# A change to a kernel

A Trainium2 kernel in raw Bass. Each change is traced through the code before it is run; then its result is given, and at the end why.

## The inputs

From the reference program:

~~~python
D_MODEL = 1024
BATCH = 1
SEQ = 512
DEPTH = 2
N_A = DEPTH // 2
N_B = DEPTH - N_A
D_FF = 2816
NORM_EPS = 1e-6
RW_HEAD_DIM = 64
RW_HEADS = D_MODEL // RW_HEAD_DIM
LORA_DECAY = 64
LORA_ICLR = 64
LORA_GATE = 160
RW_GN_EPS = 64e-5
NSA_HEADS = 16
NSA_GROUPS = 4
HEADS_PER_GROUP = NSA_HEADS // NSA_GROUPS
HEAD_DIM = D_MODEL // NSA_HEADS
L_CMP = 32
D_CMP = 16
L_SEL = 64
N_SEL = 16
WINDOW = 512
CMP_HIDDEN = 256
Q_BLK = 32
ROPE_THETA = 10000.0
FORCE_SCORE = 1e6
NEG_INF = -1e30
kernel_name = 'rwkv7_nsa_yoco_macaron'
~~~

The reference program's inputs, by name, type and shape:

~~~text
x: float32 [1, 512, 1024]
norm_ffn1: float32 [2, 1024]
ffn1_w_gate: float32 [2, 1024, 2816]
ffn1_w_up: float32 [2, 1024, 2816]
ffn1_w_down: float32 [2, 2816, 1024]
norm_mix: float32 [2, 1024]
norm_ffn2: float32 [2, 1024]
ffn2_w_gate: float32 [2, 1024, 2816]
ffn2_w_up: float32 [2, 1024, 2816]
ffn2_w_down: float32 [2, 2816, 1024]
rw_mu: float32 [1, 6, 1024]
rw_w_rkv: float32 [1, 3, 1024, 1024]
rw_w0: float32 [1, 1024]
rw_w_lora_a: float32 [1, 1024, 64]
rw_w_lora_b: float32 [1, 64, 1024]
rw_a0: float32 [1, 1024]
rw_a_lora_a: float32 [1, 1024, 64]
rw_a_lora_b: float32 [1, 64, 1024]
rw_g_lora_a: float32 [1, 1024, 160]
rw_g_lora_b: float32 [1, 160, 1024]
rw_k_k: float32 [1, 1024]
rw_k_a: float32 [1, 1024]
rw_r_k: float32 [1, 16, 64]
rw_gn_w: float32 [1, 1024]
rw_gn_b: float32 [1, 1024]
rw_w_o: float32 [1, 1024, 1024]
kv_norm: float32 [1024]
kv_w: float32 [1024, 1536]
kv_k_norm: float32 [3, 64]
cmp_pos_k: float32 [32, 64]
cmp_k_w1: float32 [2048, 256]
cmp_k_w2: float32 [256, 64]
cmp_pos_v: float32 [32, 64]
cmp_v_w1: float32 [2048, 256]
cmp_v_w2: float32 [256, 64]
nsa_w_q: float32 [1, 1024, 1072]
nsa_q_norm: float32 [1, 64]
nsa_w_o: float32 [1, 1024, 1024]
~~~

## The kernel

This version passes the check below. Parts that the changes do not touch are left out, as marked.

~~~python
from contextlib import ExitStack
import numpy as np
import concourse.bass as bass
from concourse import mybir
ALU = mybir.AluOpType
ACT = mybir.ActivationFunctionType
AX = mybir.AxisListType
F32 = mybir.dt.float32
F32R = mybir.dt.float32r
P = 128
T = 512
D = 1024
ND = D // P
# ... lines 14 to 23 left out
class Core:
    def __init__(self, nc, ctx, ins, consts):
        self.nc, self.ins, self.consts = nc, ins, consts
        sb = lambda name, shape, dt=F32: ctx.enter_context(nc.sbuf_tensor(name, shape, dt))
        self.x = sb("x_res", [P, ND, T])
        self.ones = sb("ones", [P, P])
# ... lines 30 to 36 left out
        self.rows = n
# ... lines 38 to 50 left out
    core.whi = sb("w_hi", [P, SLOTS, KMAX, P], F32R)
    core.wlo = sb("w_lo", [P, SLOTS, KMAX, P], F32R)
def open_stage(core, ctx, tag, names):
    nc = core.nc
    s = {n: nc.alloc_semaphore(f"{n}_{tag}") for n in names}
    sb = lambda name, shape, dt=F32: ctx.enter_context(nc.sbuf_tensor(f"{name}_{tag}", shape, dt))
# ... lines 57 to 80 left out
def load_unit(sp, s, core, slot, count, source, cols=None):
# ... lines 82 to 84 left out
def split_unit(dve, s, core, slot, rounds, count, k, m=P, cols=None):
# ... lines 86 to 105 left out
    def __init__(self, core, ctx, tag, wide=(), narrow=(), early=(), over_ring=(), over_h=(), kept=None):
        self.core, self.nc, self.ctx, self.tag = core, core.nc, ctx, tag
# ... lines 108 to 125 left out
        self.bank = ctx.enter_context(self.nc.psum_tensor(f"bank_{tag}", [P, 8, T], F32))
# ... lines 127 to 140 left out
    def cols(self, u):
        m = self.units[u].shape[2]
        return slice(P - m, P) if u in self.right else slice(0, m)
# ... lines 144 to 152 left out
        self.region, self.core, self.gain, self.ready, self.shared = region, region.core, gain, ready, shared
# ... lines 154 to 157 left out
        self.rows = ND * sum(n.gain is not None for n in region.norms)
        self.sums = sum(not n.shared for n in region.norms)
        region.norms.append(self)
    def scalar_tile(self, act, d):
        core, s, A = self.core, self.s, self.core.nc.scalar.activation
# ... lines 163 to 180 left out
        core, s = self.core, self.s
# ... lines 182 to 214 left out
        self.region, self.core = region, region.core
# ... lines 216 to 219 left out
        self.rows, self.sums = NF * len(region.halves), ND * len(self.groups) * len(region.halves)
        region.halves.append(self)
        self.gate = w_gate.rearrange("(k p) f -> p k f", p=P)
# ... lines 223 to 234 left out
        core, ring, unit = self.core, self.region.ring, self.base
# ... lines 236 to 254 left out
        core, s, region, V = self.core, self.s, self.region, self.core.nc.vector
        ring, bank = region.ring, region.bank
# ... lines 257 to 265 left out
                    V.tensor_tensor(region.gsc[:, j], bank[:, j], region.rstd[:], ALU.mult).then_inc(s["gate"], 1)
# ... lines 267 to 285 left out
        core, s, region = self.core, self.s, self.region
        ring, bank, ahi, alo = region.ring, region.bank, region.ahi, region.alo
# ... lines 288 to 339 left out
        s, region, A = self.s, self.region, self.core.nc.scalar.activation
# ... lines 341 to 382 left out
    tiles = [("r", d) for d in range(ND)]
# ... lines 384 to 388 left out
class Mix:
    def __init__(self, region, tag, rkv, lora, h, extra, one_mu):
        core, ins = region.core, region.core.ins
        self.region, self.core, self.rkv, self.lora, self.h, self.one_mu = region, core, rkv, lora, h, one_mu
        self.s = region.signals(tag, MIX_SEMS)
        self.tiles = mix_tiles()
        wide = [ins["rw_w_rkv"][0, c].rearrange("(k p) e -> p k e", p=P) for c in range(3)]
        narrow = {"lw": ins["rw_w_lora_a"][0], "la": ins["rw_a_lora_a"][0], "lg": ins["rw_g_lora_a"][0]}
        sources, self.units, right = [], [], []
# ... lines 398 to 428 left out
        core = self.core
        core.nc.vector.scalar_tensor_tensor(out=self.h[:, d, 1:T + 1], in0=core.x[:, d], scalar=core.vec("norm_mix", 0)[:, d:d + 1],
                                            in1=self.region.rstd[:], op0=ALU.mult, op1=ALU.mult).then_inc(self.s["h"], 1)
# ... lines 432 to 434 left out
        at = self.core.row["rw_mu"] + self.column(m)
        self.core.nc.vector.scalar_tensor_tensor(out=self.slot(m), in0=self.h[:, d, 0:T], scalar=self.core.vecs[:, at:at + 1], in1=self.slot(m),
                                                 op0=ALU.mult, op1=ALU.add).then_inc(self.s["mix32"], 1)
# ... lines 438 to 464 left out
    def part_tile(self, act, m):
# ... lines 466 to 469 left out
        self.core.nc.scalar.activation(self.slot(m), self.h[:, d, 1:T + 1], ACT.Copy,
                                       scale=self.one_mu[:, self.column(m):self.column(m) + 1]).then_inc(s["tmp"], 1)
# ... lines 472 to 475 left out
    def scalar(self, act):
        s, region, A = self.s, self.region, self.core.nc.scalar.activation
# ... lines 478 to 486 left out
        for u, (name, j) in enumerate(self.units):
# ... lines 488 to 501 left out
            else:
                act.wait_ge(s["pad"], 1)
                cols = region.cols(self.base + u)
# ... lines 505 to 507 left out
        for turn in range(2):
# ... lines 509 to 543 left out
C = 64
NC_ = T // C
NT = T // P
KAPPA = float(np.exp(-0.5))
LEVELS = (1, 2, 4, 8, 16, 32)
LN_SCALE = 2.0 ** 16
W0H, A0H, KK, HKA, OKA, RK, GNW, GNB = range(8)
A0, A1, KB, TB, DB, EB, P0, P1 = range(8)
READY = 3
PART = ND - 1
def recurrence(core, tag, rkv, lora, yhi, ylo, ring_at):
    nc, ins = core.nc, core.ins
    with ExitStack() as ctx:
        s, sb, ps = open_stage(core, ctx, tag, list(PAIR_EVENTS) + ["consts", "pv", "zeroed", "whole", "filled"])
        def at(eng, p, name, k):
            if 0 <= p < ND:
                eng.wait_ge(s[name], p * PAIR_EVENTS[name] + k)
# ... lines 561 to 569 left out
        pv = sb("pv", [P, ND, 8])
        wab, gb = sb("wab", [P, P]), sb("gb", [P, 2, P])
        ctr, qs = sb("ctr", [P, NC_]), sb("qs", [P, NC_])
# ... lines 573 to 576 left out
        ar = [sb(f"ar{n}", [P, NT, 2, P]) for n in range(2)]
        bt, kt = row("bt"), row("kt")
        vtok = [sb(f"vtok{n}", [P, NT, P]) for n in range(2)]
        ktok = sb("ktok", [P, NT, P])
# ... lines 581 to 584 left out
        r, k, v, sg, cum, ce = (row(n) for n in ("r", "k", "v", "sg", "cum", "ce"))
# ... lines 586 to 589 left out
        ta, sqk, kk0, kf, a1 = (row(n) for n in ("ta", "sqk", "kk0", "kf", "a1"))
# ... lines 591 to 594 left out
        cc, tw = cum, sg
        eex, ep, em = ce, sg, cc
        inv, kp = sqk, kf
        kk, beta = kk0, a1
        bl, kl = sb("bl", [P, 2, NT, 3, C]), sb("kl", [P, 2, NT, 2, C])
        yt, xt = (sb(n, [P, 2, NT, C]) for n in ("yt", "xt"))
        blocks = sb("blocks", [P, len(LEVELS), 2, NT, C])
        au = [sb(f"au{h}", [P, NT, P]) for h in range(2)]
        rp, ft, zq, st = row("rp"), sb("ft", [P, NC_, C]), sb("zq", [P, NC_, C]), sb("st", [P, NC_, C])
        ysb, sqy = [core.sq[:, 0], row("ysb1")[:], row("ysb2")[:]], [core.sq[:, 1], row("sqy")[:]]
        rs = sqy
        yn = row("yn")
        bank = ps("bank", [P, 8, T])
        block = ctx.enter_context(nc.Block())
        def tiles(view):
            return view.rearrange("p (t c) -> p t c", t=NT)
        def half(b):
            return slice(C * b, C * b + C)
        def cols(t):
            return slice(t * C, (t + 1) * C)
        def by_parity(view):
            return view.rearrange("p (t b c) -> p b t c", b=2, c=C)
        def parity_banks(banks, span):
            return bank[:, banks, span].rearrange("p b (t c) -> p b t c", c=C)
        quarters = [(b, h) for b in range(2) for h in range(2)]
        LAST = len(LEVELS)
        LAST = len(LEVELS)
        def side(h, b, t, level):
            return half(b ^ t % 2 if level == LAST else b ^ h * (level % 2))
        def place(h, t):
            return 2 * (t // 2) + h
        crossed = [(t, h, b) for u in range(0, NT, 2) for h in range(2) for b in range(2) for t in (u, u + 1)]
        HALF = slice(0, NT * C)
        @block.sync
        def _(sp):
            rows = lambda c, p: rkv[c].rearrange("(e p) t -> e p t", p=P)[p]
            def load(p):
# ... lines 632 to 651 left out
                sp.dma_start(v[:], rows(2, p)).then_inc(s["lv"], 16)
# ... lines 653 to 657 left out
        def _(pe):
            mm = nc.tensor.matmul
            def rates(p):
                at(pe, p, "wab", 32)
                at(pe, p - 1, "aw", 1)
# ... lines 663 to 669 stand in the diff
                if n == 0:
                    at(pe, p, "gbl", 32)
                    at(pe, p, "ta", 1)
                m = mm(bank[:, P1], gb[:, n], lora["lg"][:, n], start=(n == 0), stop=(n == 1))
# ... lines 674 to 681 stand in the diff
                    m = mm(bank[:, TB, t * P:(t + 1) * P], v[:, t * P:(t + 1) * P], center[:], start=True, stop=True)
                m.then_inc(s["vturn"], 1)
            def bonus(p):
# ... lines 685 to 701 stand in the diff
                    for b, h in quarters:
# ... lines 703 to 708 stand in the diff
                for t in range(NT):
                    for b, h in quarters:
                        m = mm(bank[half(b), P0 + h, t * P:(t + 1) * P], kt[half(h), t * P + C * b:t * P + C * b + C], A[half(h), t, :, half(b)],
                               start=True, stop=True)
                m.then_inc(s["score"], 1)
            def variance(p, b):
                if 0 <= p < ND:
                    at(pe, p, "sqy", 1)
                    if b == P0:
# ... lines 718 to 748 stand in the diff
                            m = nc.tensor.transpose(bank[:, TB, at0:at0 + P], a, core.ident[:])
                        else:
                            for b in range(2):
                                m = mm(bank[side(0, b, t, LAST), TB, at0:at0 + P], a[:, half(b)], core.ident[:], start=True, stop=True)
# ... lines 753 to 757 left out
            def lak_v(p):
                at(pe, p, "kl", 2)
                for t, h, b in crossed:
                    m = mm(bank[side(h, b, t, LAST), P0 + t % 2, cols(place(h, t))], kl[half(b), h, t, 0], vtok[p % 2][half(b), t, half(h)],
                           start=True, stop=True)
                m.then_inc(s["lakv"], 1)
            def solve(p):
                at(pe, p, "xt", 1)
                at(pe, p, "tok", 1)
                at(pe, p, "aw", 1)
                for t, h, b in crossed:
# ... lines 769 to 797 stand in the diff
            def chain(p, c):
                if not 0 <= p < ND:
                    return
# ... lines 801 to 806 stand in the diff
                    m = mm(bank[half(h), KB, cols(c)], ft[half(h), c], zq[half(h), 0] if c == 1 else st[half(h), c], start=True, stop=True)
                m.then_inc(s["chain"], 1)
            def carried(p, chunks):
                if not 0 <= p < ND:
# ... lines 811 to 816 stand in the diff
                for c in chunks:
                    for h in range(2):
                        m = mm(bank[half(h), EB, cols(c)], zq[half(h), 0] if c == 1 else st[half(h), c], rp[half(h), c * C:(c + 1) * C],
# ... lines 820 to 822 left out
            def output_part(p, u):
                at(pe, p, "pair", 1)
                mm(bank[:, A0 + u], ohi[:, u, p], yhi[:, p], start=(p == 0), stop=False)
# ... lines 826 to 871 stand in the diff
            at(pe, last, "rp", 1)
            at(pe, last, "f", 1)
            pe.wait_ge(s["whole"], 2 * 2)
# ... lines 875 to 885 left out
                output_part(p, 0)
                output_part(p, 1)
        @block.scalar
# ... lines 889 to 911 stand in the diff
                at(act, p - 5, "gated", 1)
                A(gsb[p % 5][:], bank[:, P1], ACT.Copy).then_inc(s["gsb"], 1)
            def logs(p):
                at(act, p, "clip", 1)
                A(inv[:], sqk[:], ACT.Ln, scale=LN_SCALE).then_inc(s["lnk"], 1)
            def logs_of_output(p, b):
                if 0 <= p < ND:
                    at(act, p, "var", 1)
                    A(rs[p % 2], bank[:, b], ACT.Ln, scale=1.0 / C, bias=core.eps[:, 1:2]).then_inc(s["lny"], 1)
            def roots(p):
                at(act, p, "lnk", 1)
                A(inv[:], inv[:], ACT.Exp, scale=-0.5, bias=half_log[:, 0:1]).then_inc(s["inv"], 1)
            def roots_of_output(p):
# ... lines 925 to 940 stand in the diff
                A(line(vtok[p % 2][:]), bank[:, TB], ACT.Copy).then_inc(s["vtok"], 1)
            def turned(p, n):
                at(act, p, "turn", n + 1)
                if n == 0:
                    A(aw[:, :, :, 0], bank[:, TB].rearrange("p (n u c) -> p n u c", n=2, c=C), ACT.Copy).then_inc(s["tok"], 1)
                else:
                    A(bl[:, :, :, 2] if n == 1 else ktok[:].rearrange("p t (h c) -> p h t c", h=2),
                      bank[:, TB].rearrange("p (t h c) -> p h t c", t=NT, h=2), ACT.Copy).then_inc(s["tok"], 1)
            def lak_v(p):
                at(act, p, "lakv", 1)
                A(aw[:, :, :, 1], parity_banks(slice(P0, P1 + 1), HALF), ACT.Copy).then_inc(s["aw"], 1)
            def turned_product(p, level):
                at(act, p, "yt_mm", level)
                A(yt[:].rearrange("p h t c -> p h (t c)"), bank[:, DB:EB + 1, HALF], ACT.Copy).then_inc(s["yt"], 1)
            def solved(p):
                at(act, p, "au_mm", 1)
                A(line(au[0][:]), bank[:, A0], ACT.Copy).then_inc(s["au0"], 1)
# ... lines 958 to 964 stand in the diff
                    at(act, p - 2, "yn", 1)
                    A(sqy[p % 2], ysb[p % 3], ACT.Square).then_inc(s["sqy"], 1)
            def rounded(p):
                if 0 <= p < ND:
                    at(act, p, "gated", 1)
# ... lines 970 to 1023 stand in the diff
            squares(last)
            rounded(last - 1)
            logs_of_output(last, P0)
            roots_of_output(last)
            rounded(last)
        @block.gpsimd
        def _(pool):
            G = nc.gpsimd
            def keys(p):
                at(pool, p, "sqk", 2)
                at(pool, p, "sg", 2)
                G.tensor_tensor(kp[:], k[:], kf[:], ALU.mult).then_inc(s["pk"], 1)
            def rate_keys(p):
                at(pool, p, "sg", 3)
                at(pool, p, "inv", 1)
                G.tensor_tensor(kk[:], kk0[:], inv[:], ALU.mult).then_inc(s["pk"], 1)
                at(pool, p, "pk", 2)
                G.tensor_tensor(beta[:], kk[:], a1[:], ALU.mult).then_inc(s["pk"], 1)
            def gated(p):
                if 0 <= p < ND:
                    at(pool, p, "yn", 2)
                    G.tensor_tensor(yn[:], yn[:], gsb[p % 5][:], ALU.mult).then_inc(s["gated"], 1)
            def rounded(p):
                if 0 <= p < ND:
# ... lines 1048 to 1066 stand in the diff
            rounded(last - 3)
            for p in range(last - 2, ND):
                gated(p)
                rounded(p)
            pool.wait_ge(s["pair"], ND)
        @block.vector
        def _(dve):
            V = nc.vector
            TT = V.tensor_tensor
# ... lines 1076 to 1079 left out
            V.memset(resets[:], 1.0).then_inc(s["pv"], 1)
# ... lines 1081 to 1089 left out
            two_masks = masks[:].rearrange("p a c -> p (a c)").rearrange("p (o n) -> p o n", o=1).to_broadcast([P, NT, P])
            def key_norm(p):
                at(dve, p, "ssk", 1)
                V.tensor_scalar(sqk[:], bank[:, P0], 1e-24, None, ALU.max).then_inc(s["clip"], 1)
            def sums(p):
                at(dve, p, "sg", 1)
                at(dve, p - 1, "tilde", 4)
                V.tensor_tensor_scan(cum[:], resets[:], sg[:], 0.0, ALU.mult, ALU.add).then_inc(s["cum"], 1)
                at(dve, p, "cum", 1)
                V.tensor_scalar(ctr[:], by_chunk(cum[:])[:, :, C - 1], 0.5, None, ALU.mult).then_inc(s["ctr"], 1)
            def centers(p):
                at(dve, p, "ctr", 1)
                TT(by_chunk(cc[:]), by_chunk(cum[:]), spread(ctr[:]), ALU.subtract).then_inc(s["cc"], 1)
                at(dve, p - 1, "q", 1)
                TT(qs[:, 0:NC_ - 1], ctr[:, 0:NC_ - 1], ctr[:, 1:NC_], ALU.add).then_inc(s["qsum"], 1)
                at(dve, p, "cc", 1)
                TT(ce[:], cc[:], sg[:], ALU.subtract).then_inc(s["ce"], 1)
            def bonus_terms(p):
                at(dve, p, "lr", 16)
                at(dve, p, "pk", 1)
                at(dve, p - 1, "bsum", 1)
                V.scalar_tensor_tensor(out=rk[:], in0=r[:], scalar=pv[:, p, RK:RK + 1], in1=kp[:], op0=ALU.mult,
                                       op1=ALU.mult).then_inc(s["rk"], 1)
            def rows(p, n):
                if n == 0:
                    at(dve, p, "ep", 1)
                    at(dve, p - 2, "rp", 1)
# ... lines 1117 to 1123 stand in the diff
                elif n == 2:
                    at(dve, p, "eex", 1)
                    at(dve, p, "pk", 2)
# ... lines 1127 to 1136 stand in the diff
                if p == 0 and level == 0:
# ... lines 1138 to 1151 stand in the diff
                    TT(kl[:, h].rearrange("p t a c -> p t (a c)"), tiles(bank[:, P0 + h]), two_masks, ALU.mult).then_inc(s["kl"], 1)
            def product(p, level):
                at(dve, p, "y_lv", level)
                factor(p, level, bank[:, A0:A1 + 1, HALF])
            def inverse(p):
                at(dve, p, "yt_mm", LAST)
                eye = i64[:].rearrange("p (n t c) -> p n t c", n=1, t=1).to_broadcast([P, 2, NT, C])
                TT(xt[:], bank[:, A0:A1 + 1, HALF].rearrange("p n (t c) -> p n t c", t=NT), eye, ALU.add).then_inc(s["xt"], 1)
            def solved(p):
                at(dve, p, "au_mm", 1)
# ... lines 1162 to 1171 stand in the diff
                TT(zq[:].rearrange("p (t b) c -> p b t c", b=2), parity_banks(slice(P0, P1 + 1), HALF),
                   q[p % 4][:].rearrange("p (t b a) -> p b t a", b=2, a=1).to_broadcast([P, 2, NT, C]), ALU.mult).then_inc(s["z"], 1)
            def state(p, c):
                if 0 <= p < ND:
                    at(dve, p, "chain", c)
                    if c == 1:
                        at(dve, p, "z", 1)
                    V.scalar_tensor_tensor(out=st[:, c + 1], in0=bank[:, KB, cols(c)], scalar=q[p % 4][:, c:c + 1],
                                           in1=zq[:, c], op0=ALU.mult, op1=ALU.add).then_inc(s["state"], 1)
            def carried(p):
                if 0 <= p < ND:
# ... lines 1183 to 1185 left out
                    TT(y[:, C:], bank[:, EB, C:], y[:, C:], ALU.add).then_inc(s["yadd"], 1)
            def normalized(p):
                if 0 <= p < ND:
                    at(dve, p, "rs", 1)
                    at(dve, p - 1, "pair", 1)
                    V.scalar_tensor_tensor(out=yn[:], in0=ysb[p % 3], scalar=pv[:, p, GNW:GNW + 1], in1=rs[p % 2], op0=ALU.mult,
                                           op1=ALU.mult).then_inc(s["yn"], 1)
                    at(dve, p, "yn", 1)
                    V.scalar_tensor_tensor(out=yn[:], in0=yn[:], scalar=pv[:, p, GNB:GNB + 1], in1=bon[p % 4][:], op0=ALU.add,
                                           op1=ALU.add).then_inc(s["yn"], 1)
            def output_weights(u):
                dve.wait_ge(core.early[u], 16 * (core.stages + 1))
                V.tensor_copy(ohi[:, u], core.raw[:, u]).then_inc(s["whole"], 1)
                dve.wait_ge(s["whole"], 2 * u + 1)
# ... lines 1200 to 1250 stand in the diff
            for c in range(1, NC_ - 1):
                state(last, c)
            normalized(last - 2)
# ... lines 1254 to 1258 left out
class Add:
    def __init__(self, region, tag, yhi, ylo, weights, given, part=0, bank=None):
        self.region, self.core, self.yhi, self.ylo = region, region.core, yhi, ylo
        self.given, self.ready, self.part, self.begun = given, given[0].shape[1], part, bank
# ... lines 1263 to 1275 left out
    def sums(self, u):
        return self.begun[:, u] if self.part and u < 2 else self.region.bank[:, 4 + u % 2]
    def vector(self, dve):
        core, s, region = self.core, self.s, self.region
# ... lines 1280 to 1289 left out
        core, s, region = self.core, self.s, self.region
# ... lines 1291 to 1304 left out
G = 4
KIND = G * C
# ... lines 1307 to 1312 left out
class Heads:
    def __init__(self, region, tag, weights, units, gains, scale, banks_ss, banks_swap):
        self.region, self.core, self.units, self.gains, self.scale = region, region.core, units, gains, scale
        self.s = region.signals(tag, HEADS_SEMS)
        w, at, sources = weights.rearrange("(k p) e -> p k e", p=P), 0, []
# ... lines 1318 to 1339 left out
    def evict(self, dve, u):
        m = self.units[u][1]
        dve.wait_ge(self.region.ring["w_free"], done(self.base + u))
        self.core.nc.vector.tensor_tensor(self.xt[0:m, u % 4], self.region.bank[0:m, u % 4], self.region.rstd[0:m], ALU.mult).then_inc(self.s["xt"], 1)
# ... lines 1344 to 1349 left out
        self.core.nc.vector.scalar_tensor_tensor(out=self.n[:, r % self.keep], in0=self.xt[:, u % 4], scalar=self.gain[:, row:row + 1],
                                                 in1=self.rs[:, r % 2], op0=ALU.mult, op1=ALU.mult).then_inc(s["n"], 1)
# ... lines 1352 to 1405 left out
        s, A = self.s, self.core.nc.scalar.activation
# ... lines 1407 to 1412 left out
    def store(self, act, r):
        to = self.units[self.rotated[r]][3]
# ... lines 1415 to 1418 left out
    def store_plain(self, act, u):
        _, m, _, to = self.units[u]
# ... lines 1421 to 1444 left out
        self.last = len(units) - 1
# ... lines 1446 to 1504 left out
        self.turned = [u for u, unit in enumerate(kinds) if unit[0] == "turn"]
        self.kv, self.k_rot, self.v_tok, self.k_cmp, self.v_cmp = kv, k_rot, v_tok, k_cmp, v_cmp
        self.keep = self.slots = 2
        core, self.swap = region.core, spare[:, 0:P]
        self.xt, self.rot, self.tok, self.n, self.t1, self.t2, half = region.narrow[0]
# ... lines 1510 to 1523 left out
        self.last = len(kinds) - 1
# ... lines 1525 to 1610 left out
    def turn(self, pe, n):
        u, c = self.turned[n], self.c
        pe.wait_ge(self.s["xt"], u + 1)
        for t in range(NT):
            mm = self.core.nc.tensor.transpose(self.p_c[:, t * P:(t + 1) * P], self.xt[:, u % 4, t * P:(t + 1) * P], self.core.ident[:])
        mm.then_inc(c["turned"], 1)
# ... lines 1617 to 1676 left out
        s, c, A = self.s, self.c, self.core.nc.scalar.activation
# ... lines 1678 to 1703 left out
        A(self.rsc, self.rsc, ACT.Exp, scale=-0.5).then_inc(c["c_rs"], 1)
# ... lines 1705 to 1714 left out
        self.region, self.core, self.ready, self.out = region, region.core, ffn.x_ready(), out
        self.s = region.signals("output", ["turned", "copied", "out"])
        self.tok = region.sb("tok", [P, NT, D])
# ... lines 1718 to 1741 left out
        self.region, self.core, self.tok, self.rows, self.one_mu = region, region.core, tok, rows, one_mu
# ... lines 1743 to 1748 left out
        core, s = self.core, self.s
# ... lines 1750 to 1761 left out
                    sp.dma_start(self.rows[lo - tile * P:hi - tile * P, tile], src[lo - r:hi - r]).then_inc(s["rows"], 16)
        load_ahead(sp, core, self.region.units[0:SLOTS])
    def vector(self, dve, norm):
        core, s, V = self.core, self.s, self.core.nc.vector
# ... lines 1766 to 1787 left out
        core, s, bank = self.core, self.s, self.region.bank
# ... lines 1789 to 1803 left out
        core, s = self.core, self.s
# ... lines 1805 to 1820 left out
        region = Region(core, ctx, tag, early=[sb("tok", [P, NT, D]), sb("rows", [P, 2, P])])
# ... lines 1822 to 1828 left out
        ffn.after = mix.norm = Norm(region, None, ffn.x_ready(), last_alone=True)
# ... lines 1830 to 1876 left out
        add = Add(region, f"{tag}_o", yhi, ylo, w_o, given, part=PART, bank=bank)
# ... lines 1878 to 1881 left out
        add.after = one_.norm = Norm(region, gain_a, add.x_ready())
        one_.after = shared.norm = Norm(region, kv_gain, one_.x_ready())
        two.norm = Norm(region, gain_b, shared=True)
        two.after = heads.norm = Norm(region, gain_q, two.x_ready())
# ... lines 1886 to 1950 left out
        add = Add(region, f"{tag}_o", yhi, ylo, w_o, given)
        ffn = Ffn(region, *weights)
        add.after = ffn.norm = Norm(region, gain, add.x_ready())
        ffn.after = output = Output(region, ffn, out)
# ... lines 1955 to 2030 left out
    def at(self, eng, i, name, u):
        kinds = ATTENTION_EVENTS[name]
        whole, u = divmod(u, U)
        count = sum(st[0] in kinds for st in STEPS[:u + 1]) + whole * PER_BODY[name]
        eng.wait_ge(self.s[name], i * PER_BODY[name] + (PER_BODY[name] + count))
# ... lines 2036 to 2366 left out
def program(nc, ins, consts, out):
    with ExitStack() as ctx:
# ... lines 2369 to 2376 left out
        with ExitStack() as held:
# ... lines 2378 to 2380 left out
            with ExitStack() as output:
                yhi, ylo = (output.enter_context(nc.sbuf_tensor(n, [P, ND, T], F32R)) for n in ("y_hi", "y_lo"))
# ... lines 2383 to 2427 left out
~~~

## The check

Each version is built for the chip and then run in the instruction-level simulator with its race detector on. The run must end, and the outputs must be finite and agree with the reference within bounds. A version can fail by a data race, a semaphore race, a deadlock, NaN or inf, wrong values, a read of memory that it has not written, or a refusal by the build. The simulator fills memory that was never written with NaN and refuses most reads of bytes that still belong to an earlier tile.

## Change 1, to the kernel above

~~~diff
--- before.py
+++ after.py
@@ -663,7 +663,7 @@
                 mm(bank[:, P0], wab[0:C], lora["wa"][0:C, 0], start=True, stop=True).then_inc(s["zp"], 1)
                 mm(bank[:, P1], wab[C:P], lora["wa"][C:P, 0], start=True, stop=True).then_inc(s["ap"], 1)
             def key_norm(p):
-                at(pe, p, "sqk", 1)
+                at(pe, p, "sqk", 2)
                 at(pe, p, "tw", 1)
                 mm(bank[:, P0], core.head_ones[:], sqk[:], start=True, stop=True).then_inc(s["ssk"], 1)
             def gate(p, n):
@@ -674,8 +674,6 @@
                 if n == 1:
                     m.then_inc(s["gp"], 1)
             def values(p):
-                if p == 0:
-                    pe.wait_ge(s["consts"], 64)
                 at(pe, p, "lv", 16)
                 at(pe, p - 1, "tok", 3)
                 for t in range(NT):
@@ -685,17 +683,18 @@
                 at(pe, p, "rk", 1)
                 at(pe, p, "gsb", 1)
                 mm(bank[:, P1], core.head_ones[:], rk[:], start=True, stop=True).then_inc(s["bsum"], 1)
-            def scores(p):
+            def first_scores(p):
                 A = ar[p % 2]
-                at(pe, p, "tilde", 4)
+                at(pe, p, "tilde", 3)
                 at(pe, p, "vtok", 1)
-                at(pe, p - 1, "ysb", 1)
                 at(pe, p - 2, "state", 6)
                 for t in range(NT):
                     for b, h in quarters:
                         m = mm(bank[half(b), KB + h, cols(t)], A[half(h), t, 0, half(b)], bt[half(h), t * P + C * b:t * P + C * b + C],
                                start=True, stop=True)
                 m.then_inc(s["score"], 1)
+            def row_scores(p):
+                A = ar[p % 2]
                 at(pe, p - 1, "rp", 1)
                 at(pe, p - 1, "f", 1)
                 for t in range(NT):
@@ -703,6 +702,9 @@
                         m = mm(bank[half(b), A0 + h, t * P:(t + 1) * P], bt[half(h), t * P + C * b:t * P + C * b + C], A[half(h), t, :, half(b)],
                                start=True, stop=True)
                 m.then_inc(s["score"], 1)
+            def key_scores(p):
+                A = ar[p % 2]
+                at(pe, p, "tilde", 4)
                 at(pe, p, "clip", 1)
                 at(pe, p, "bon", 1)
                 at(pe, p - 1, "z", 1)
@@ -718,31 +720,39 @@
                         at(pe, p + 3, "clip", 1)
                         at(pe, p + 2, "aw", 1)
                     mm(bank[:, b], core.head_ones[:], sqy[p % 2], start=True, stop=True).then_inc(s["var"], 1)
-            def update(p, level):
+            def factors(p, level):
                 at(pe, p, "g", level + 1)
                 if level == 0:
                     at(pe, p, "bl", 2)
+                    return lambda t, h, on: bl[on, h, t, 0]
+                at(pe, p, "yt", level)
+                return lambda t, h, on: yt[on, h, t]
+            def update(p, level):
+                turned = factors(p, level)
+                for t in range(NT):
+                    for b, h in quarters:
+                        on, to = side(h, b, t, level), side(h, b, t, level + 1)
+                        m = mm(bank[to, A0 + h, cols(t)], turned(t, h, on), blocks[on, level, h, t], start=True, stop=True)
+                m.then_inc(s["y_lv"], 1)
+            def turned_update(p, level):
+                turned = factors(p, level)
+                if level == 0:
+                    at(pe, p - 1, "ysb", 1)
                     at(pe, p - 2, "yadd", 1)
-                else:
-                    at(pe, p, "yt", level)
-                turned = lambda t, h, on: bl[on, h, t, 0] if level == 0 else yt[on, h, t]
-                if level < LAST - 1:
-                    for t in range(NT):
-                        for b, h in quarters:
-                            on, to = side(h, b, t, level), side(h, b, t, level + 1)
-                            m = mm(bank[to, A0 + h, cols(t)], turned(t, h, on), blocks[on, level, h, t], start=True, stop=True)
-                    m.then_inc(s["y_lv"], 1)
-                    for t in range(NT):
-                        for b, h in quarters:
-                            on, to = side(h, b, t, level), side(h, b, t, level + 1)
-                            m = mm(bank[to, DB + h, cols(t)], blocks[on, level, h, t], turned(t, h, on), start=True, stop=True)
-                else:
-                    for t, h, b in crossed:
-                        on, to = side(h, b, t, level), side(h, b, t, LAST)
-                        m = mm(bank[to, A0 + (h ^ t % 2), cols(t)], blocks[on, level, h, t], turned(t, h, on), start=True, stop=True)
+                for t in range(NT):
+                    for b, h in quarters:
+                        on, to = side(h, b, t, level), side(h, b, t, level + 1)
+                        m = mm(bank[to, DB + h, cols(t)], blocks[on, level, h, t], turned(t, h, on), start=True, stop=True)
+                m.then_inc(s["yt_mm"], 1)
+            def inverse(p):
+                turned = factors(p, LAST - 1)
+                for t, h, b in crossed:
+                    on, to = side(h, b, t, LAST - 1), side(h, b, t, LAST)
+                    m = mm(bank[to, A0 + (h ^ t % 2), cols(t)], blocks[on, LAST - 1, h, t], turned(t, h, on), start=True, stop=True)
                 m.then_inc(s["yt_mm"], 1)
             def turn(p, n):
                 if n == 0:
+                    at(pe, p, "g", 1)
                     for t in range(NT):
                         a, at0 = ar[p % 2][:, t, 0], (t % 2 * 2 + t // 2) * P
                         if t % 2 == 0:
@@ -769,29 +779,32 @@
                     on, at0 = side(h, b, t, LAST), place(h, t) * P
                     m = mm(bank[half(b), A0 + t % 2, at0:at0 + P], xt[on, h ^ t % 2, t], aw[on, t % 2, place(h, t)], start=True, stop=True)
                 m.then_inc(s["au_mm"], 1)
-            def outer(p):
-                V_, K_ = vtok[p % 2], ktok
+            def within(p):
                 at(pe, p, "au0", 1)
                 at(pe, p, "au1", 1)
-                at(pe, p, "tok", 3)
+                at(pe, p, "yt", LAST - 1)
+                at(pe, p - 1, "yadd", 1)
+                for t in range(NT):
+                    for b, h in quarters:
+                        mm(bank[half(h), DB + b, cols(t)], vtok[p % 2][half(b), t, half(h)], kl[half(b), h, t, 1], start=True, stop=False)
+                    for b, h in quarters:
+                        m = mm(bank[half(h), DB + b, cols(t)], au[t % 2][half(b), place(h, t), C:P], bl[half(b), h, t, 1], start=False, stop=True)
+                m.then_inc(s["within"], 1)
+            def transitions(p):
+                at(pe, p, "tok", 2)
                 for t in range(NT):
                     for b, h in quarters:
                         m = mm(bank[half(h), A0 + b, t * P:(t + 1) * P], au[t % 2][half(b), place(h, t), 0:C], bl[half(b), h, t, 1:3],
                                start=True, stop=True)
                 m.then_inc(s["rp_mm"], 1)
-                at(pe, p + 1, "vtok", 1)
-                for t in range(NT):
-                    for b, h in quarters:
-                        mm(bank[half(h), TB + b, cols(t)], V_[half(b), t, half(h)], kl[half(b), h, t, 1], start=True, stop=False)
-                    for b, h in quarters:
-                        m = mm(bank[half(h), TB + b, cols(t)], au[t % 2][half(b), place(h, t), C:P], bl[half(b), h, t, 1], start=False, stop=True)
-                m.then_inc(s["within"], 1)
+            def sources(p):
+                at(pe, p, "tok", 3)
                 at(pe, p + 1, "clip", 1)
                 at(pe, p + 1, "bon", 1)
                 at(pe, p - 2, "lny", 1)
                 for t in range(NT):
                     for b, h in quarters:
-                        mm(bank[half(h), P0 + b, cols(t)], K_[half(b), t, half(h)], V_[half(b), t, half(h)], start=True, stop=False)
+                        mm(bank[half(h), P0 + b, cols(t)], ktok[half(b), t, half(h)], vtok[p % 2][half(b), t, half(h)], start=True, stop=False)
                     for b, h in quarters:
                         m = mm(bank[half(h), P0 + b, cols(t)], bl[half(b), h, t, 2], au[t % 2][half(b), place(h, t), C:P], start=False, stop=True)
                 m.then_inc(s["z_mm"], 1)
@@ -801,6 +814,7 @@
                 if c == 1:
                     at(pe, p, "f", 1)
                     at(pe, p, "z", 1)
+                    at(pe, p + 1, "g", 1)
                 else:
                     at(pe, p, "state", c - 1)
                 for h in range(2):
@@ -811,6 +825,7 @@
                     return
                 if chunks[0] == 1:
                     at(pe, p, "rp", 1)
+                    at(pe, p, "ysb", 1)
                     at(pe, p + 1, "yt", LAST - 1)
                 if chunks[-1] > 1:
                     at(pe, p, "state", chunks[-1] - 1)
@@ -826,46 +841,63 @@
                 mm(bank[:, A0 + u], ohi[:, u, p], ylo[:, p], start=False, stop=False)
                 mm(bank[:, A0 + u], olo[:, u, p], yhi[:, p], start=False, stop=False)
             def step(p):
-                ahead = p + 1 < ND
-                scores(p)
-                update(p, 0)
+                row_scores(p)
+                key_scores(p)
+                turn(p, 0)
+                turned_update(p, 0)
+                turn(p, 1)
                 chain(p - 1, 1)
                 lak_v(p)
+                update(p, 0)
+                prepare_rates(p + 1)
                 update(p, 1)
-                if ahead:
-                    rates(p + 1)
-                turn(p, 0)
                 chain(p - 1, 2)
+                turned_update(p, 1)
+                prepare_norm(p + 1)
                 update(p, 2)
-                if ahead:
-                    key_norm(p + 1)
-                turn(p, 1)
                 chain(p - 1, 3)
+                turned_update(p, 2)
+                chain(p - 1, 4)
+                turn(p, 2)
                 update(p, 3)
-                if ahead:
-                    gate(p + 1, 0)
-                    gate(p + 1, 1)
-                chain(p - 1, 4)
+                turned_update(p, 3)
+                variance(p - 2, P0)
                 update(p, 4)
-                variance(p - 2, P0)
-                turn(p, 2)
                 chain(p - 1, 5)
-                if ahead:
-                    values(p + 1)
+                turned_update(p, 4)
                 chain(p - 1, 6)
-                update(p, 5)
+                prepare_gate(p + 1)
+                inverse(p)
                 carried(p - 1, range(1, NC_))
                 solve(p)
-                if ahead:
-                    bonus(p + 1)
-                outer(p)
-            rates(0)
-            key_norm(0)
-            gate(0, 0)
-            gate(0, 1)
-            values(0)
-            bonus(0)
+                prepare_bonus(p + 1)
+                within(p)
+                transitions(p)
+                sources(p)
+                prepare_scores(p + 1)
+            def prepare_rates(p):
+                if p < ND:
+                    rates(p)
+            def prepare_norm(p):
+                if p < ND:
+                    key_norm(p)
+            def prepare_gate(p):
+                if p < ND:
+                    gate(p, 0)
+                    gate(p, 1)
+            def prepare_bonus(p):
+                if p < ND:
+                    bonus(p)
+            def prepare_scores(p):
+                if p < ND:
+                    values(p)
+                    first_scores(p)
             pe.wait_ge(s["consts"], 64)
+            prepare_rates(0)
+            prepare_norm(0)
+            prepare_gate(0)
+            prepare_bonus(0)
+            prepare_scores(0)
             for p in range(ND):
                 step(p)
             last = ND - 1
@@ -889,23 +921,29 @@
         def _(act):
             A = nc.scalar.activation
             line = lambda view: view.rearrange("p t c -> p (t c)")
+            def scaled_key(p):
+                at(act, p, "lk", 16)
+                at(act, p - 1, "tilde", 4)
+                A(kk0[:], k[:], ACT.Copy, scale=pv[:, p, KK:KK + 1]).then_inc(s["sqk"], 1)
             def key_square(p):
                 at(act, p, "lk", 16)
                 at(act, p - 1, "pk", 2)
                 A(sqk[:], k[:], ACT.Square, scale=pv[:, p, KK:KK + 1]).then_inc(s["sqk"], 1)
-                at(act, p - 1, "tilde", 4)
-                A(kk0[:], k[:], ACT.Copy, scale=pv[:, p, KK:KK + 1]).then_inc(s["sqk"], 1)
-            def rates(p):
+            def decay_tanh(p):
                 at(act, p, "zp", 1)
                 at(act, p - 1, "tilde", 4)
                 A(tw[:], bank[:, P0], ACT.Tanh, scale=0.5, bias=pv[:, p, W0H:W0H + 1]).then_inc(s["tw"], 1)
+            def rate_tanh(p):
                 at(act, p, "ap", 1)
                 A(ta[:], bank[:, P1], ACT.Tanh, scale=0.5, bias=pv[:, p, A0H:A0H + 1]).then_inc(s["ta"], 1)
+            def decay_rates(p):
                 at(act, p, "tw", 1)
                 A(sg[:], tw[:], ACT.Identity, scale=0.5, bias=halves[:, 0:1]).then_inc(s["sg"], 1)
+            def key_factors(p):
                 at(act, p, "ta", 1)
                 A(kf[:], ta[:], ACT.Identity, scale=pv[:, p, HKA:HKA + 1], bias=pv[:, p, OKA:OKA + 1]).then_inc(s["sg"], 1)
             def key_rates(p):
+                at(act, p, "ta", 1)
                 A(a1[:], ta[:], ACT.Identity, scale=0.5, bias=halves[:, 0:1]).then_inc(s["sg"], 1)
             def gate(p):
                 at(act, p, "gp", 1)
@@ -925,16 +963,17 @@
                 if 0 <= p < ND:
                     at(act, p, "lny", 1)
                     A(rs[p % 2], rs[p % 2], ACT.Exp, scale=-0.5).then_inc(s["rs"], 1)
-            def decays(p, part):
-                if part == 0:
-                    at(act, p, "ce", 1)
-                    A(eex[:], ce[:], ACT.Exp, scale=-KAPPA).then_inc(s["eex"], 1)
-                    A(ep[:], cc[:], ACT.Exp, scale=-KAPPA).then_inc(s["ep"], 1)
-                else:
-                    at(act, p, "ep", 1)
-                    at(act, p, "qsum", 1)
-                    A(em[:], cc[:], ACT.Exp, scale=KAPPA).then_inc(s["em"], 1)
-                    A(q[p % 4][:], qs[:], ACT.Exp, scale=-KAPPA).then_inc(s["q"], 1)
+            def rising(p):
+                at(act, p, "ce", 1)
+                A(ep[:], cc[:], ACT.Exp, scale=-KAPPA).then_inc(s["ep"], 1)
+                at(act, p, "ep", 1)
+                A(em[:], cc[:], ACT.Exp, scale=KAPPA).then_inc(s["em"], 1)
+            def before(p):
+                at(act, p, "ce", 1)
+                A(eex[:], ce[:], ACT.Exp, scale=-KAPPA).then_inc(s["eex"], 1)
+            def chunk_decays(p):
+                at(act, p, "qsum", 1)
+                A(q[p % 4][:], qs[:], ACT.Exp, scale=-KAPPA).then_inc(s["q"], 1)
             def values(p):
                 at(act, p, "vturn", 1)
                 at(act, p - 2, "within", 1)
@@ -958,7 +997,7 @@
             def outer(p):
                 at(act, p, "within", 1)
                 at(act, p - 3, "yn", 1)
-                A(by_parity(ysb[p % 3]), parity_banks(slice(TB, DB + 1), HALF), ACT.Copy).then_inc(s["ysb"], 1)
+                A(by_parity(ysb[p % 3]), parity_banks(slice(DB, EB + 1), HALF), ACT.Copy).then_inc(s["ysb"], 1)
             def squares(p):
                 if 0 <= p < ND:
                     at(act, p, "yadd", 1)
@@ -970,54 +1009,66 @@
                     A(yhi[:, p], yn[:], ACT.Copy).then_inc(s["yhi"], 1)
             def step(p):
                 ahead = p + 1 < ND
+                turned(p, 0)
+                turned_product(p, 1)
+                if ahead:
+                    scaled_key(p + 1)
+                lak_v(p)
+                turned(p, 1)
                 if ahead:
                     key_square(p + 1)
-                turned_product(p, 1)
-                lak_v(p)
+                    decay_tanh(p + 1)
                 turned_product(p, 2)
                 if ahead:
-                    rates(p + 1)
-                turned(p, 0)
+                    decay_rates(p + 1)
+                    rate_tanh(p + 1)
                 turned_product(p, 3)
-                turned(p, 1)
+                squares(p - 2)
                 if ahead:
-                    key_rates(p + 1)
-                rounded(p - 4)
+                    key_factors(p + 1)
                 turned_product(p, 4)
                 if ahead:
                     logs(p + 1)
-                    gate(p + 1)
                 logs_of_output(p - 2, P0)
                 turned_product(p, 5)
-                turned(p, 2)
                 if ahead:
                     roots(p + 1)
-                    values(p + 1)
-                if ahead:
-                    decays(p + 1, 0)
+                    gate(p + 1)
+                    key_rates(p + 1)
                 solved(p)
                 if ahead:
-                    decays(p + 1, 1)
+                    rising(p + 1)
+                turned(p, 2)
+                roots_of_output(p - 2)
+                if ahead:
+                    before(p + 1)
+                    values(p + 1)
+                rounded(p - 3)
+                if ahead:
+                    chunk_decays(p + 1)
                 outer(p)
-                squares(p - 1)
-                roots_of_output(p - 2)
             for dst, name in ((i64, "c_i64"), (masks, "c_masks"), (merge, "c_merge"), (center, "c_center")):
                 act.dma_start(dst[:], core.consts[name]).then_inc(s["consts"], 16)
             act.wait_ge(s["pv"], 2)
+            scaled_key(0)
             key_square(0)
-            rates(0)
-            key_rates(0)
+            decay_tanh(0)
+            decay_rates(0)
+            rate_tanh(0)
+            key_factors(0)
             act.wait_ge(s["consts"], 64)
             logs(0)
             roots(0)
-            decays(0, 0)
-            decays(0, 1)
+            key_rates(0)
             gate(0)
+            rising(0)
+            before(0)
             values(0)
+            chunk_decays(0)
             for p in range(ND):
                 step(p)
             last = ND - 1
-            rounded(last - 3)
+            squares(last - 1)
             logs_of_output(last - 1, P0)
             roots_of_output(last - 1)
             rounded(last - 2)
@@ -1048,19 +1099,16 @@
                     at(pool, p, "yhi", 1)
                     G.tensor_tensor(ylo[:, p], yn[:], fp(yhi[:, p]), ALU.subtract).then_inc(s["pair"], 1)
             def step(p):
-                ahead = p + 1 < ND
-                if ahead:
-                    keys(p + 1)
                 rounded(p - 4)
                 gated(p - 3)
-                if ahead:
+                if p + 1 < ND:
+                    keys(p + 1)
                     rate_keys(p + 1)
-            pool.wait_ge(s["pv"], 2)
-            keys(0)
             pool.wait_ge(s["consts"], 64)
             ones = lambda count: i64[:].rearrange("p (n c) -> p n c", n=1).to_broadcast([P, count, C])
+            G.tensor_copy(blocks[:].rearrange("p l n t c -> p (l n t) c"), ones(2 * NT * len(LEVELS))).then_inc(s["filled"], 1)
+            keys(0)
             rate_keys(0)
-            G.tensor_copy(blocks[:].rearrange("p l n t c -> p (l n t) c"), ones(2 * NT * len(LEVELS))).then_inc(s["filled"], 1)
             for p in range(ND):
                 step(p)
             last = ND - 1
@@ -1117,7 +1165,6 @@
                     at(dve, p, "lr", 16)
                     TT(ar[p % 2][:, :, 1], tiles(r[:]), tiles(ep[:]), ALU.mult).then_inc(s["tilde"], 1)
                 elif n == 1:
-                    at(dve, p, "em", 1)
                     at(dve, p, "pk", 1)
                     at(dve, p - 1, "turn", 3)
                     TT(kt[:], kp[:], em[:], ALU.mult).then_inc(s["tilde"], 1)
@@ -1127,10 +1174,13 @@
                     V.scalar_tensor_tensor(out=ar[p % 2][:, :, 0], in0=tiles(kk[:]), scalar=-1.0, in1=tiles(eex[:]), op0=ALU.mult,
                                            op1=ALU.mult).then_inc(s["tilde"], 1)
                 else:
+                    at(dve, p, "em", 1)
                     at(dve, p, "pk", 3)
+                    at(dve, p - 1, "turn", 2)
                     TT(bt[:], beta[:], em[:], ALU.mult).then_inc(s["tilde"], 1)
             def bonus(p):
                 at(dve, p, "bsum", 1)
+                at(dve, p, "lv", 16)
                 at(dve, p - 4, "yn", 2)
                 TT(bon[p % 4][:], bank[:, P1], v[:], ALU.mult).then_inc(s["bon"], 1)
             def factor(p, level, products):
@@ -1138,14 +1188,13 @@
                     dve.wait_ge(s["filled"], 1)
                 mask = merge[:, level].bitcast(mybir.dt.uint32).rearrange("p (n t c) -> p n t c", n=1, t=1).to_broadcast([P, 2, NT, C])
                 V.copy_predicated(blocks[:, level], mask, products.rearrange("p n (t c) -> p n t c", t=NT)).then_inc(s["g"], 1)
-            def scores(p):
-                def evict(h):
-                    TT(bl[:, h, :, 0:2].rearrange("p t a c -> p t (a c)"), tiles(bank[:, A0 + h]), two_masks, ALU.mult).then_inc(s["bl"], 1)
+            def first_factor(p):
                 at(dve, p, "score", 1)
                 factor(p, 0, bank[:, KB:TB + 1, HALF])
+            def row_scores(p):
                 at(dve, p, "score", 2)
-                evict(0)
-                evict(1)
+                for h in range(2):
+                    TT(bl[:, h, :, 0:2].rearrange("p t a c -> p t (a c)"), tiles(bank[:, A0 + h]), two_masks, ALU.mult).then_inc(s["bl"], 1)
             def key_scores(p):
                 at(dve, p, "score", 3)
                 for h in range(2):
@@ -1162,10 +1211,12 @@
                 V.tensor_copy(au[1][:].rearrange("p t c -> p (t c)"), bank[:, A1]).then_inc(s["au1"], 1)
             def query(p):
                 at(dve, p, "rp_mm", 1)
-                both = bank[:, A0:A1 + 1].rearrange("p b (t u c) -> p b t u c", u=2, c=C)
-                TT(by_parity(rp[:]), both[:, :, :, 0], ar[p % 2][:, :, 1].rearrange("p t (b c) -> p b t c", b=2), ALU.add).then_inc(s["rp"], 1)
+                rows_ = bank[:, A0:A1 + 1].rearrange("p b (t u c) -> p b t u c", u=2, c=C)[:, :, :, 0]
+                TT(by_parity(rp[:]), rows_, ar[p % 2][:, :, 1].rearrange("p t (b c) -> p b t c", b=2), ALU.add).then_inc(s["rp"], 1)
+            def transition(p):
                 eye = i64[:].rearrange("p (b t c) -> p b t c", b=1, t=1).to_broadcast([P, 2, NT, C])
-                TT(ft[:].rearrange("p (t b) c -> p b t c", b=2), both[:, :, :, 1], eye, ALU.add).then_inc(s["f"], 1)
+                moved = bank[:, A0:A1 + 1].rearrange("p b (t u c) -> p b t u c", u=2, c=C)[:, :, :, 1]
+                TT(ft[:].rearrange("p (t b) c -> p b t c", b=2), moved, eye, ALU.add).then_inc(s["f"], 1)
             def sources(p):
                 at(dve, p, "z_mm", 1)
                 at(dve, p, "q", 1)
@@ -1200,51 +1251,61 @@
                 TT(olo[:, u], core.raw[:, u], fp(ohi[:, u]), ALU.subtract).then_inc(s["whole"], 1)
             def step(p):
                 ahead = p + 1 < ND
-                scores(p)
+                row_scores(p)
                 key_scores(p)
+                normalized(p - 3)
                 product(p, 1)
                 state(p - 1, 1)
+                state(p - 1, 2)
                 product(p, 2)
-                state(p - 1, 2)
-                product(p, 3)
-                state(p - 1, 3)
                 if ahead:
                     key_norm(p + 1)
-                    sums(p + 1)
                 else:
                     output_weights(0)
+                state(p - 1, 3)
+                product(p, 3)
+                state(p - 1, 4)
                 product(p, 4)
-                state(p - 1, 4)
                 if ahead:
-                    centers(p + 1)
-                    bonus_terms(p + 1)
+                    sums(p + 1)
                 else:
                     output_weights(1)
                 state(p - 1, 5)
+                if ahead:
+                    bonus_terms(p + 1)
                 product(p, 5)
                 state(p - 1, 6)
+                if ahead:
+                    centers(p + 1)
                 inverse(p)
-                normalized(p - 3)
                 carried(p - 1)
                 solved(p)
                 if ahead:
+                    rows(p + 1, 0)
                     bonus(p + 1)
-                    rows(p + 1, 0)
+                    rows(p + 1, 3)
                 query(p)
                 if ahead:
-                    for n in range(1, 4):
-                        rows(p + 1, n)
+                    rows(p + 1, 2)
+                transition(p)
+                if ahead:
+                    rows(p + 1, 1)
                 else:
                     output_weights(2)
                 sources(p)
+                if ahead:
+                    first_factor(p + 1)
+            dve.wait_ge(s["consts"], 64)
             key_norm(0)
             sums(0)
+            bonus_terms(0)
             centers(0)
-            bonus_terms(0)
-            for n in range(4):
-                rows(0, n)
+            rows(0, 0)
             bonus(0)
-            dve.wait_ge(s["consts"], 64)
+            rows(0, 3)
+            rows(0, 2)
+            rows(0, 1)
+            first_factor(0)
             for p in range(ND):
                 step(p)
             last = ND - 1
~~~

### Trace

**1. Hunks, in order.**
- PE `key_norm` waits `sqk` 2. `values` loses its consts wait.
- `scores` splits into `first_scores` (KB, TB), `row_scores` (A0, A1) and `key_scores` (P0, P1).
- `update` splits into `update` (A0/A1, `y_lv`), `turned_update` (DB/EB, `yt_mm`) and `inverse`. `turn(p, 0)` gains `g` 1.
- `outer` becomes `within` (now DB/EB instead of TB/DB), `transitions` and `sources`.
- `chain` gains `g` of p+1. `carried` gains `ysb`. The PE order changes.
- ACT: keys, rates and decays are split. `outer` evicts DB/EB. `squares` moves to p-2 and `rounded` to p-3.
- Pool: the `pv` wait goes and `blocks` is filled first.
- DVE: the row order becomes 0, 3, 2, 1. `bonus` waits `lv`, `factor(p, 0)` moves into the previous step, and `query` is split.

**2. Does each new `tilde` count name the right writer?** The increments are 1 = `ar[..,1]`, 2 = `bt`, 3 = `ar[..,0]`, 4 = `kt`. `first_scores` reads `ar[..,0]` and `bt` behind 3. `row_scores` also needs `ar[..,1]`, count 1. `key_scores` reads `kt` behind 4. `rows(p, 1)` drops its `em` wait, but `rows(p, 3)` runs earlier on DVE and waits `em` 1. Overwriting `bt` needs all PE readers of p-1 gone. `at(dve, p - 1, "turn", 2)` follows `first_scores` and `row_scores` in PE order, and matmuls complete in order. `kt` uses `turn` 3, which follows `key_scores`.

**3. ACT aliases.** `kk`=`kk0`, `beta`=`a1`, `kp`=`kf`, `inv`=`sqk`, `ep`=`tw`=`sg`, `em`=`cc`=`cum`, `eex`=`ce`.
- `scaled_key` waits `tilde` 4 of p-1, so the last read of `kk` is over. `key_square` waits `pk` 2, the last read of `inv`.
- `rising` waits `ce` 1, which DVE posts after reading `cc` and `sg`. It writes `ep`, waits `ep`, then overwrites `cc` with `em`.
- `before` reads `ce` in place. `ce` is not an alias of `sg`, so running it after `ep` is harmless.
- The `sg` order stays decay 1, `kf` 2, `a1` 3. Pool's waits of 2 and 3 match.

**4. Scores and the early level-0 factor.** At the end of step p, `values(p+1)` writes TB after `tok` 3 of p. ACT evicts it (`vtok`), and `first_scores(p+1)` writes KB/TB after that `vtok` and after `state` 6 of p-1. DVE reads them in `first_factor(p+1)`. In step p+1, `turn` rewrites TB only after `g` 1, and `chain(p, 1)` rewrites KB after `at(pe, p + 1, "g", 1)`. `score` reaches 3p+1, 3p+2, 3p+3 in that order. `blocks[:,0]` is rewritten after score 1, which follows every PE read of it in the prior step.

**5. The levels.** Five `update` calls give `y_lv` 5. Five `turned_update` calls plus `inverse` give `yt_mm` 6. Can ACT overwrite `yt` under a reader? `turned_product(p, L+1)` waits `yt_mm` L+1. For L = 1..4, `update(p, L)` precedes `turned_update(p, L)` on PE, so both reads are finished. At L = 0 the order is reversed, but `factors` returns `bl`, not `yt`. `inverse` reads `yt` at count 5, and the next write waits for the next pair. A0/A1 are rewritten behind `bl` 2 at level 0 and `g` L+1 later.

**6. Does `within` collide in DB/EB?** DB and EB were read by ACT up to `yt` 5, which is waited for. `carried(p-1)` filled EB and DVE adds it; `at(pe, p - 1, "yadd", 1)` closes that. ACT's `outer` reads `slice(DB, EB + 1)`, the banks now written, over all four `cols(t)`. `carried(p)` then waits `ysb` of p and `turned_update(p+1, 0)` waits `ysb` of p. For each t, the four starts touch distinct (bank, partition half) pairs before their four additions, so no start clears an open sum.

**7. P0 and P1.** `rates(p+1)` waits `aw` of p. `key_norm` waits `tw`, and `gate` waits `ta`. `variance(p-2, P0)` waits `clip` of p+1. `bonus` waits `gsb`. `sources(p)` waits `clip` and `bon` of p+1 and `lny` of p-2. `key_scores(p+1)` waits `z` of p. Each reader is covered.

**8. Middle trip p=4, for a cycle.**
- PE `turned_update(4,0)` needs DVE `bl`. `update` 1 needs product 1 and `yt` 1.
- DVE state 1 and 2 precede product 2. PE supplies chain 2 after update 1 and `rates(5)`, whose `aw` comes from ACT `lak_v(4)`.
- `key_norm(5)` on PE needs `tw(5)`, and ACT issues that before `turned_product` 2.
- DVE then waits `ssk(5)`, chain 3 (after update 2, g 3 already posted), y 3, chain 4, y 4.
- `bonus_terms(5)` needs Pool `keys(5)`. Pool first needs `yhi(0)` from ACT step 3 and `yn` 2 of pair 1. `normalized(1)` is early in this DVE step, with `rs(1)` from ACT step 3.
- `key_factors(5)` on ACT needs `yt_mm` 3 and `yadd(2)`, both earlier. Chain 5, y 5 and chain 6 follow, with PE issuing y 5 ahead of chain 5; `update(4, 4)` waits only for g 5 and `yt` 4.
- DVE `rows(5,3)` needs `pk` 3. ACT issued `roots(5)` and `key_rates(5)` before `solved(4)`. No cycle appears.

**9. First trip.** ACT issues the four constant DMAs before any wait, so the early consts waits on PE, DVE and Pool are met. PE reaches `bonus(0)` needing `rk` and `gsb`. ACT's `gate(0)` precedes `rising(0)`, and DVE's `bonus_terms(0)` precedes `centers(0)`. Pool's dropped `pv` wait leaves `keys(0)` behind `sqk` 2 and `sg` 2. `filled` precedes it, and `first_factor(0)` waits for it.

**10. Last trip.** In step 7 ACT squares pair 5 and rounds pair 4. The tail squares 6 and 7 and rounds 5, 6, 7, so none is missed. `squares(6)` needs `yadd(6)`, from DVE step 7. The remaining PE tail is partly left out.

**11. Ring depths.** `ysb` has 3 slots guarded by `yn` 1 of p-3. `sqy` has 2 and `squares(p-2)` waits `yn` 1 of p-4. `bon` has 4 with `yn` 2 of p-4. `gsb` has 5 with `gated` of p-5. `vtok(p+1)` is written after `vturn(p+1)`, behind `sources(p-1)` on PE.

**12. Who protects `v` from the next load?** PE `values(p)` used to precede `bonus(p)`, so `bon` implied the transposing read was done. Now `values(p)` comes later, so `bon` alone no longer shows that read done, and the load of pair p+1 must be ordered after it too, for instance by `vturn`. The lines that hold the sync queue's waits are left out. DVE's own dependence on arrival is covered by the new `at(dve, p, "lv", 16)`.

**13. Weighing.** The printed counts, aliases, banks and queue orders all close. The riskiest printed new access is `within` into EB, closed by `at(pe, p - 1, "yadd", 1)` together with the `ysb` waits. What remains open is the unseen waits ahead of the `v` load: there would be a data race if none of them covered the read in `values`. The forecast is a pass.

Verdict before the run: it passes the check (chance of passing: 80 in 100).

### Result

The version passed the check. It also gave the right result on a Trainium2 chip.

## Why change 1 passed

A near version failed with a data race:

~~~text
RaceCondition: Single-core race (core 0)
READ(v_rec) without proper synchronization with prior op WRITE(v_rec) that updates lv_rec to 16, but this READ only waited on lv_rec >= 0. The prior op is SDMA packets on HWDGE queue of SP (qSPDynamicHW) engines 0,1,2,3,4,5,6,7,8,9,10,11,12,13,14,15 (#120 on engine 0).
Prior Instruction I-3760 :  SP DMACopy out=[dt.float32@v_rec_set:[[512, 128], [1, 512]]] in=[dt.float32@rkv_scratch_set+1048576:[[512, 128], [1, 512]]] queue=qSPDynamicHW mode=Copy oob_is_err=True cce_op=AluOpType.bypass single_packet=False ant_dge_precooked=True  update:S[lv_rec]+=16
[cut]
~~~

From that version to this one:

~~~diff
--- before.py
+++ after.py
@@ -1181,4 +1181,5 @@
             def bonus(p):
                 at(dve, p, "bsum", 1)
+                at(dve, p, "lv", 16)
                 at(dve, p - 4, "yn", 2)
                 TT(bon[p % 4][:], bank[:, P1], v[:], ALU.mult).then_inc(s["bon"], 1)
~~~

The easiest place to break is the first DVE read of `v`. `bonus(p)` multiplies `bank[:, P1]` by `v[:]` behind `at(dve, p, "bsum", 1)`. In the kernel before the change, PE ran `values(p)`, with its `at(pe, p, "lv", 16)`, ahead of `bonus(p)`, so `bsum` also implied that `v` had landed.

Change 1 puts `prepare_bonus` ahead of `prepare_scores`, and `values` is now inside the latter. PE's `bonus` waits only for `rk` and `gsb`, and neither depends on `v`. The new `at(dve, p, "lv", 16)` restores the order.

The near version lacks exactly that line. Its message names the SP write of `v_rec` from offset 1048576, which is 2 × 1024 × 512, row block 2 at pair 0, and a READ that waited only on `lv_rec >= 0`. The cut message does not show the reading instruction; DVE's multiply in `bonus(0)` is the likely one, since this line alone cures it.

The deciding rule comes from the message and the Trainium skill's page on DMA: only the full 16 means the data has landed. The other moved accesses have printed waits, such as `at(pe, p - 1, "yadd", 1)` before `within` writes EB.

The trace in hindsight. The forecast was right. Step 12 decided it: it saw that `values` now follows `bonus` on PE and that DVE's need is met by the new `lv` wait. The counts recheck: `tilde` order, five `turned_update` calls plus `inverse` giving `yt_mm` 6, tail squares 6 and 7. Step 12 left open the unseen wait before the next `v` load, in left-out lines; the passing check reports no race there, and the chip run gave the right result. Step 10 left part of the PE tail unseen, which the check likewise passed.

To carry over. When a change reorders two blocks on one engine, find each other engine that relied on the second block's semaphore to imply the first block's DMA wait, and check that it now waits for that DMA itself or for a semaphore that still implies such a wait.
